# A change to a kernel

A Trainium2 kernel in raw Bass. Each change is traced through the code before it is run; then its result is given, and at the end why.

## The inputs

From the reference program:

~~~python
D_MODEL = 1024
BATCH = 1
SEQ = 128
DEPTH = 2
DEC_BATCH = 1
DEC_SEQ = 256
PAST_LEN = 128
GRID_W = 64
HEAD_DIM = 64
ATTN_SCALE = HEAD_DIM ** -0.5
H_A = 4
W_A = H_A * HEAD_DIM
RET_CHUNK = 64
GN_EPS = 1e-5
H_B = 6
KV_B = 2
W_B = H_B * HEAD_DIM
KV_W_B = KV_B * HEAD_DIM
WINDOW = 128
BAND_BLOCK = 128
ROPE_BASE = 10000.0
H_C = 6
W_C = H_C * HEAD_DIM
NA_ROWS = 8
NA_COLS = 16
NA_QBLK = 16
NA_KCOLS = 32
MIX_WIDTH = W_A + W_B + W_C
SPLIT_POINTS = (W_A, 2 * W_A, 3 * W_A, 4 * W_A, 4 * W_A + W_B, 4 * W_A + W_B + KV_W_B,
                4 * W_A + W_B + 2 * KV_W_B, 4 * W_A + W_B + 2 * KV_W_B + W_C,
                4 * W_A + W_B + 2 * KV_W_B + 2 * W_C)
IN_WIDTH = 4 * W_A + W_B + 2 * KV_W_B + 3 * W_C
N_EXPERTS = 64
TOP_K = 6
N_GROUPS = 8
TOPK_GROUPS = 4
D_EXPERT = 256
D_SHARED = 256
ROUTE_SCALE = 2.5
MOE_BLOCK = 128
ALPHA = (2 * DEPTH) ** 0.25
BETA = (8 * DEPTH) ** -0.25
LN_EPS = 1e-5
NEG_INF = -1e30
~~~

The reference program's inputs, by name, type and shape:

~~~text
x_prompt: float32 [1, 128, 1024]
x_sample: float32 [1, 256, 1024]
state_ret_fwd: float32 [1, 2, 4, 64, 64]
state_ret_bwd: float32 [1, 2, 4, 64, 64]
cache_win_k: float32 [1, 2, 2, 128, 64]
cache_win_v: float32 [1, 2, 2, 128, 64]
cache_na_k: float32 [1, 2, 6, 128, 64]
cache_na_v: float32 [1, 2, 6, 128, 64]
c: float32 [1, 1024]
c_ctx: float32 [1024]
w_in: float32 [2, 1024, 2816]
w_out: float32 [2, 1024, 1024]
ret_decay_fwd: float32 [2, 4]
ret_decay_bwd: float32 [2, 4]
ret_gn_g: float32 [2, 256]
ret_gn_b: float32 [2, 256]
win_sink: float32 [2, 6]
na_rpb: float32 [2, 6, 15, 31]
w_mod: float32 [2, 1024, 6144]
b_mod: float32 [2, 6144]
ln1_g: float32 [2, 1024]
ln1_b: float32 [2, 1024]
ln2_g: float32 [2, 1024]
ln2_b: float32 [2, 1024]
w_router: float32 [2, 1024, 64]
b_router: float32 [2, 64]
w_expert_gu: float32 [2, 64, 1024, 512]
w_expert_down: float32 [2, 64, 256, 1024]
w_shared_gu: float32 [2, 1024, 512]
w_shared_down: float32 [2, 256, 1024]
~~~

## The kernel

This version passes the check below. Parts that the changes do not touch are left out, as marked.

~~~python
import numpy as np
import concourse.bass as bass
from concourse import mybir
from contextlib import ExitStack
F32 = mybir.dt.float32
F32R = mybir.dt.float32r
I32 = mybir.dt.int32
ALU = mybir.AluOpType
ACT = mybir.ActivationFunctionType
AX = mybir.AxisListType
P = 128
DM = 1024
KD = DM // P
DEPTH = 2
TILES = 3
TOK = TILES * P
HD = 64
CH = 512
W_IN = 2816
QA, KA, VA, GA, QB, KB, VB, QC, KC, VC = 0, 256, 512, 768, 1024, 1408, 1536, 1664, 2048, 2432
H_A, H_B, H_C = 4, 6, 6
SCALE = HD ** -0.5
ALPHA = float((2 * DEPTH) ** 0.25)
EPS = 1e-5
# ... lines 25 to 27 left out
E = 64
# ... lines 29 to 32 left out
NG = 4
ND = 2
UN = 4
MODC = 6 * DM // CH
# ... lines 37 to 44 stand in the diff
    p = np.arange(P)[:, None]
# ... lines 46 to 60 left out
    c0 = np.clip(qc - 8, 0, 48)
# ... lines 62 to 80 left out
    put("empty", np.tile([1.0 * FAR, 1.0 * FAR, 0.0], E)[None, :])
# ... lines 82 to 88 stand in the diff
    names += [("qkT", b) for b in range(15)] + [("kctxT", 0), ("kctxT", 1)]
    for h in range(H_A):
# ... lines 91 to 104 left out
    names += [("sgu", t) for t in range(TILES)]
    for t in range(TILES):
        names += [("shT", t), ("sy", t, 0), ("sy", t, 1)]
# ... lines 108 to 115 stand in the diff
    soft = [(m, t, h) for t in range(TILES) for m in "BC" for h in (0, 3)]
    with ExitStack() as ctx:
        begins = {}
        def sb(name, cols, dt=F32, rows=P):
# ... lines 120 to 122 left out
        def rounded(name, base, cols, at=0):
# ... lines 124 to 127 left out
        ring = [sb(f"ring{i}", KD * CH) for i in range(NG)]
# ... lines 129 to 131 left out
        rows = sb("rows", DM)
        condT = sb("condT", KD * 2)[:].rearrange("p (k c) -> p k c", c=2)
# ... lines 134 to 136 left out
        psum = [ctx.enter_context(nc.psum_tensor(f"bank{i}", [P, 512], F32)) for i in range(8)]
# ... lines 138 to 140 left out
        class Carve:
            def __init__(self, base, at=0):
                self.base, self.at = base, at
            def __call__(self, n):
                self.at += n
                assert self.at <= self.base.shape[1], self.at
# ... lines 147 to 154 stand in the diff
        qkT = c(15 * TOK).rearrange("p (b t) -> p b t", b=15)
        c = Carve(A, TILES * DM)
        xg = [c(DM), c(DM)]
# ... lines 158 to 162 left out
        table = c(TILES * E * 3).rearrange("p (t e v) -> p t e v", t=TILES, e=E)
# ... lines 164 to 177 left out
        gn = c(2 * 256)
# ... lines 179 to 188 left out
        down = [c(2 * DM).rearrange("p (k n) -> p k n", k=2) for _ in range(ND)]
        gateb = c(2 * DM).rearrange("p (c d) -> p c d", c=2)
        lnb = c(2 * DM).rearrange("p (r d) -> p r d", r=2)
# ... lines 192 to 216 left out
        slot_idx = sb("slot_idx", 2 * (E + 2), I32)[:].rearrange("p (v e) -> p v e", v=2)
        slot_w = sb("slot_w", E)
        now_idx = [sb(f"now_idx{i}", 1, I32) for i in range(4)]
        c = Carve(cmisc)
# ... lines 221 to 228 stand in the diff
                ("cst_loaded", "tokens_loaded", "cond_loaded", "cond_turned", "cond_done", "far_set"))
            blk0 = c0.enter_context(nc.Block())
            @blk0.sync
            def _(sp):
# ... lines 233 to 235 left out
                sp.dma_start(cond[0:KD, :], a["c_ctx"].rearrange("(k p) -> k p", p=P)).then_inc(cond_loaded, 16)
                sp.dma_start(cond[KD:2 * KD, :], a["c"][0].rearrange("(k p) -> k p", p=P)).then_inc(cond_loaded, 16)
# ... lines 238 to 254 left out
        with ExitStack() as lctx:
            l = lctx.enter_context(nc.Fori(0, DEPTH))
            def at_layer(name):
                return a[name][bass.ds(l, 1)]
# ... lines 259 to 261 left out
            def sem(name):
                layer_sems.append(lctx.enter_context(nc.semaphore(name)))
                return layer_sems[-1]
            full = [sem(f"bank_full{i}") for i in range(8)]
            free = [sem(f"bank_free{i}") for i in range(8)]
            ring_ready = [sem(f"ring_ready{i}") for i in range(NG)]
# ... lines 268 to 274 stand in the diff
            bias_loaded, bias_masked = sem("bias_loaded"), sem("bias_masked")
            small_ready, gn_ready = sem("small_ready"), sem("gn_ready")
            dneg_ready, softplus_ready, lg_ready = sem("dneg_ready"), sem("softplus_ready"), sem("lg_ready")
            act_step = sem("act_step")
            decay_raw, decay_cut, decay_ready = sem("decay_raw"), sem("decay_cut"), sem("decay_ready")
            pa_ready, zeta_ready, kz_ready = sem("pa_ready"), sem("zeta_ready"), sem("kz_ready")
            qx_raw, qx_ready, state_ready = sem("qx_raw"), sem("qx_ready"), sem("state_ready")
            var_ready, root_ready, gate_ready, ya_written = sem("var_ready"), sem("root_ready"), sem("gate_ready"), sem("ya_written")
            neg_ready, sinkx_ready, exp_done = sem("neg_ready"), sem("sinkx_ready"), sem("exp_done")
            probT_ready, y_written, yT_ready = sem("probT_ready"), sem("y_written"), sem("yT_ready")
            b_ready, x_ready, lvar_ready, lroot_ready = sem("b_ready"), sem("x_ready"), sem("lvar_ready"), sem("lroot_ready")
            wr_loaded, xm_saved, score_ready, mask_ready = sem("wr_loaded"), sem("xm_saved"), sem("score_ready"), sem("mask_ready")
            most_ready, xg_zeroed = sem("most_ready"), sem("xg_zeroed")
            table_empty, entries_ready, entries_sent, table_loaded = (
# ... lines 289 to 295 stand in the diff
                        ("slots_ready", "gathered0", "gathered1", "xT_full", "xT_ready",
# ... lines 297 to 299 left out
            MAIN, OVER = pass_sems("main"), pass_sems("over")
# ... lines 301 to 306 left out
            def done(eng, name):
                b, n = groups[name]
                eng.wait_ge(full[b], n + 1)
                return psum[b]
            def give(ins, name):
                ins.then_inc(free[groups[name][0]], 1)
# ... lines 313 to 315 left out
            soft_of = {g: s for g, s in enumerate(soft)}
            last_c1 = max(g for g, s in enumerate(soft) if s[:2] == ("C", 1))
            ring_base = [(CHUNKS - i + NG - 1) // NG for i in range(NG)]
# ... lines 319 to 328 stand in the diff
                        done(sp, last_use[n - NG])
# ... lines 330 to 341 stand in the diff
                        for name, w in (("ret_gn_g", 256), ("ret_gn_b", 256), ("b_router", E), ("win_sink", H_B),
# ... lines 343 to 349 stand in the diff
                        kv = kctx.rearrange("p (h d) -> p h d", d=HD)
# ... lines 351 to 361 left out
                def load_bias(t):
                    rp = at_layer("na_rpb")
                    for rr in range(2):
                        r = 2 * t + 1 - rr
# ... lines 366 to 386 stand in the diff
                sp.wait_ge(yT_ready, 8)
                sp.wait_ge(caches_stored, 64)
                sp.wait_ge(states_stored, 32)
                sp.dma_start(down[0], at_layer("w_shared_down").rearrange("a (k p) n -> p (a k) n", p=P)).then_inc(down_ready[0], 16)
                sp.dma_start(wr, at_layer("w_router").rearrange("a (k p) e -> p (a k) e", p=P)).then_inc(wr_loaded, 16)
# ... lines 392 to 423 left out
                sp.dma_start(scratch_x.rearrange("(t p) d -> p t d", p=P), xm).then_inc(xm_saved, 16)
                expert_loads(MAIN, 0)
                sp.wait_ge(most_ready, 1)
                with sp.If(sp.value_load(most[0:1, 0:1], min_val=0, max_val=TOK) > P):
                    sp.wait_ge(MAIN["pass_done"], 1)
                    expert_loads(OVER, 0)
                    sp.wait_ge(OVER["pass_done"], 1)
                    expert_loads(OVER, 1)
# ... lines 432 to 445 stand in the diff
                ident, flip, ones, before = const("ident"), const("flip"), const("ones"), const("before")
                def begin(name):
                    assert next(turn) == name, name
                    b, n = groups[name]
                    if n > 0:
                        pe.wait_ge(free[b], n)
                    return psum[b]
                def end(ins, name):
                    ins.then_inc(full[groups[name][0]], 1)
# ... lines 455 to 463 stand in the diff
                    for c_ in range(2):
                        for f in range(2):
                            spread(("m", which, c_, f, 0), sc + c_, CH * f, CH)
# ... lines 467 to 472 left out
                def turn_x(which):
                    for t in range(TILES):
                        for g in range(2):
                            name = ("xT", which, t, g)
                            bank = begin(name)
# ... lines 478 to 499 stand in the diff
                        ins = pe.matmul(bank[:, 0:cols], xmT[:, k, P * t:P * t + P], w[:, k, 0:cols],
                                        start=(k == 0), stop=(k == KD - 1))
# ... lines 502 to 505 left out
                for b, col in enumerate(qk_cols):
                    bank = begin(("qkT", b))
                    for t in range(TILES):
                        src = ksw[:, t, :] if col is None else h[:, t, col:col + P]
# ... lines 510 to 527 left out
                for hh in range(H_A):
# ... lines 529 to 534 left out
                    for t in (1, 2):
# ... lines 536 to 538 left out
                        for r in range(2):
# ... lines 540 to 545 stand in the diff
                    for hh in range(H_A):
# ... lines 547 to 578 left out
                def mix(g):
# ... lines 580 to 582 left out
                    for i in range(3):
                        bank = begin(("pT", g, i))
# ... lines 585 to 590 stand in the diff
                        pe.wait_ge(probT_ready, 3 * g + i + 1)
# ... lines 592 to 599 left out
                    end(ins, ("pv", g))
# ... lines 601 to 608 stand in the diff
                for b, col in enumerate(y_cols):
                    bank = begin(("yT", b))
# ... lines 611 to 616 stand in the diff
                    for t in range(TILES):
                        w = chunk(MODC + INC + n)
# ... lines 619 to 711 left out
                with pe.If(pe.value_load(most[0:1, 0:1], min_val=0, max_val=TOK) > P):
# ... lines 713 to 718 stand in the diff
                def link(ins):
# ... lines 720 to 736 stand in the diff
                dec = small[:, DEC:DEC + 8]
                link(dve.tensor_scalar(dneg, dec, -1.0, None, ALU.mult))
# ... lines 739 to 741 left out
# ... lines 742 to 747 stand in the diff
                            tiles = (0,) if c_ == 0 else (1, 2)
# ... lines 749 to 753 left out
                            dve.wait_ge(free[groups[("m", which, c_, f, 0)][0]], groups[("m", which, c_, f, 0)][1] + 1)
# ... lines 755 to 761 left out
                for i, (n, t) in enumerate(HG):
                    if i % 2 == 0:
                        cols = min(CH, W_IN - CH * n)
# ... lines 765 to 770 left out
                r1, r2, r3, r4 = (rt[:, 256 * i:256 * i + 256].rearrange("p (h d) -> p h d", h=8) for i in range(4))
# ... lines 772 to 853 left out
                def weigh(g):
# ... lines 855 to 865 left out
                    dve.sem_inc(free[groups[("pv", g)][0]], 1)
                    dve.sem_inc(y_written, 1)
                for g in range(len(soft) + 1):
                    if g < len(soft):
# ... lines 870 to 901 stand in the diff
                dve.wait_ge(score_ready, 1)
                link(dve.tensor_tensor(sel[:, :, 0:E], score, small[:, 0:E].unsqueeze(1).to_broadcast([P, TILES, E]), ALU.add))
# ... lines 904 to 950 left out
                dve.sem_inc(free[groups[("pos",)][0]], 1)
                dve.tensor_copy(most[:, 0:1], wsum[:, 4:5]).then_inc(most_ready, 1)
                def shared_tail(t):
                    bank = done(dve, ("shT", t))
                    link(dve.tensor_copy(shT, bank[:, 0:2 * P].rearrange("p (k t) -> p k t", k=2)))
                    dve.sem_inc(free[groups[("shT", t)][0]], 1)
                    dve.sem_inc(shT_ready, 1)
                    dve.wait_ge(xm_saved, 16)
# ... lines 959 to 964 stand in the diff
                    if t >= 2:
                        done(dve, ("shT", t - 2))
                    link(dve.tensor_tensor(hid_s[t % 2], sg_s[t], bank[:, F:2 * F], ALU.mult))
                    dve.sem_inc(free[groups[("sgu", t)][0]], 1)
# ... lines 969 to 974 stand in the diff
                    if p:
                        dve.wait_ge(MAIN["pass_done"], 1)
                    if q:
                        dve.wait_ge(S["pass_done"], q)
                    else:
                        dve.sem_inc(S["hid_ready"], 2)
# ... lines 981 to 989 stand in the diff
# ... lines 990 to 993 left out
                        dve.tensor_copy(ys[s][:, CH:DM], psum[6][:, :]).then_inc(S["ys_ready"], 1)
                    def low_weights(it, i, j):
                        dve.wait_ge(S["wh_ready"], it * (2 * UN) + (2 * (b + i) + j + 1))
                        half = slice(4 * j, 4 * j + 4)
                        dve.tensor_tensor(w_lo[i % UN][:, half, :], ring_view(i % UN)[:, half, :], w_hi[j].bitcast(F32), ALU.subtract).then_inc(S["wl_ready"], 1)
# ... lines 999 to 1031 left out
                with dve.If(dve.value_load(most[0:1, 0:1], min_val=0, max_val=TOK) > P):
# ... lines 1033 to 1057 stand in the diff
                act.activation(lg, lg, ACT.Ln, bias=1.0).then_inc(softplus_ready, 1)
                bank = done(act, ("gn",))
                give(act.activation(gn, bank[:, :], ACT.Copy), ("gn",))
                act.wait_ge(free[groups[("gn",)][0]], groups[("gn",)][1] + 1)
                act.sem_inc(gn_ready, 1)
# ... lines 1063 to 1072 left out
                for i, (n, t) in enumerate(HG):
                    if i % 2 == 1:
                        cols = min(CH, W_IN - CH * n)
# ... lines 1076 to 1084 left out
                for r, ramp in enumerate(("from_start", "from_end")):
                    for hh in range(H_A):
                        p0 = 64 * (hh % 2)
                        act.activation(qx[p0:p0 + 64, r, hh // 2, :], const(ramp)[p0:p0 + 64, :], ACT.Exp,
                                       scale=lg[p0:p0 + 64, 4 * r + hh:4 * r + hh + 1]).then_inc(act_step, 1)
                act.wait_ge(act_step, 11)
                act.sem_inc(qx_raw, 1)
                for hh in range(H_A):
                    if hh:
                        act.wait_ge(decay_ready, hh)
                    act.activation(decay_f, const("absdiff"), ACT.Exp, scale=lg[:, hh:hh + 1]).then_inc(decay_raw, 1)
                    act.activation(decay_b, const("absdiff"), ACT.Exp, scale=lg[:, 4 + hh:5 + hh]).then_inc(decay_raw, 1)
                    if hh == 0:
                        for g, n in ((0, 4), (1, 1)):
                            bank = done(act, ("kctxT", g))
                            give(act.activation(kctxT[:, 4 * g:4 * g + n, :], bank[:, 0:P * n].rearrange("p (b k) -> p b k", b=n),
                                                ACT.Copy), ("kctxT", g))
                            act.wait_ge(free[groups[("kctxT", g)][0]], groups[("kctxT", g)][1] + 1)
# ... lines 1103 to 1110 stand in the diff
                        nk = P if t == 0 else 3 * P
                        for i in range(3):
                            bank = done(act, ("pT", g - 1, i))
                            give(act.activation(probT[:, i, 0:nk], bank[:, 0:nk], ACT.Copy), ("pT", g - 1, i))
                            act.wait_ge(free[groups[("pT", g - 1, i)][0]], groups[("pT", g - 1, i)][1] + 1)
                            act.sem_inc(probT_ready, 1)
                    if g < len(soft):
# ... lines 1118 to 1120 left out
                        for i in range(3):
                            c_ = 3 * g + i
# ... lines 1123 to 1125 left out
                        if m == "B":
                            act.wait_ge(sinkx_ready, sum(s[0] == "B" for s in soft[:g + 1]))
                            act.activation(sinke[:, 3 * g:3 * g + 3], sinkx[:, 3 * g:3 * g + 3], ACT.Exp).then_inc(act_step, 1)
                            act.wait_ge(act_step, 11 + sum(s[0] == "B" for s in soft[:g + 1]))
                        for i in range(3):
# ... lines 1131 to 1136 stand in the diff
                    act.wait_ge(free[groups[("yT", b)][0]], groups[("yT", b)][1] + 1)
# ... lines 1138 to 1144 stand in the diff
                        for f in range(2):
                            bank = done(act, ("b", which, r, f))
                            dst = (gateb[:, r, :] if r < 2 else lnb[:, r - 2, :])[:, CH * f:CH * f + CH]
# ... lines 1148 to 1157 stand in the diff
                act.activation(score, bank[:, 0:TILES * E].rearrange("p (t e) -> p t e", t=TILES), ACT.Sigmoid).then_inc(score_ready, 1)
                act.wait_ge(score_ready, 1)
                act.sem_inc(free[groups[("logit",)][0]], 1)
# ... lines 1161 to 1203 left out
                with act.If(act.value_load(most[0:1, 0:1], min_val=0, max_val=TOK) > P):
# ... lines 1205 to 1213 stand in the diff
                    pool.wait_ge(bias_loaded, 32 * H_C * (t + 1))
                    nm = const("na_mask").unsqueeze(1).to_broadcast([P, H_C, 256])
                    pool.tensor_tensor(nab, nab, nm, ALU.add).then_inc(bias_masked, 1)
                mask_bias(0)
                for hh in range(H_A):
                    pool.wait_ge(decay_raw, 2 * hh + 2)
                    pool.affine_select(out=decay_f, in_=decay_f, compare_op=ALU.is_ge, fill=0.0, base=-P,
                                       pattern=[[1, TOK]], channel_multiplier=-1)
# ... lines 1222 to 1227 stand in the diff
                    pool.indirect_dma_start(slots, bass.IndirectOffsetOnAxis(ap=place_i[:, j:j + 1], axis=0),
# ... lines 1229 to 1231 left out
                pool.dma_start(table.rearrange("p t e v -> p t (e v)"), slots.rearrange("(t p e) v -> p t (e v)", p=P, e=E)).then_inc(table_loaded, 16)
# ... lines 1233 to 1238 left out
                def expert_pass(S, q):
# ... lines 1240 to 1278 left out
                    pool.sem_inc(S["pass_done"], 1)
                expert_pass(MAIN, 0)
                pool.wait_ge(most_ready, 1)
                with pool.If(pool.value_load(most[0:1, 0:1], min_val=0, max_val=TOK) > P):
                    expert_pass(OVER, 0)
# ... lines 1284 to 1289 stand in the diff
            nc.gpsimd.dma_reset(range(numbers[0], numbers[-1] + 1))
# ... lines 1291 to 1324 left out
~~~

## The check

Each version is built for the chip and then run in the instruction-level simulator with its race detector on. The run must end, and the outputs must be finite and agree with the reference within bounds. A version can fail by a data race, a semaphore race, a deadlock, NaN or inf, wrong values, a read of memory that it has not written, or a refusal by the build. The simulator fills memory that was never written with NaN and refuses most reads of bytes that still belong to an earlier tile.

## Change 1, to the kernel above

~~~diff
--- before.py
+++ after.py
@@ -37,8 +37,9 @@
 INC = (W_IN + CH - 1) // CH
 OUTC = DM // CH
 CHUNKS = MODC + INC + OUTC + 1
-NROW = 17
-LN_ROW, SMALL_ROW = 12, 16
+EARLY = 4
+LATE = MODC - EARLY
+LN_ROW, SMALL_ROW, BIAS_ROW, LATE_ROW, OUT_ROW = 4, 8, 32, 64, 96
 SINK, DEC = 64, 70
 CONSTS = {}
 def constants():
@@ -82,7 +83,7 @@
     return np.ascontiguousarray(np.concatenate(parts, 1))
 NCONST = constants().shape[1] - 3 * E
 def psum_groups():
-    names = [("mod", n) for n in range(MODC)] + [("small",), ("gn",)]
+    names = [("mod", n) for n in range(EARLY)] + [("small",), ("gn",)]
     names += [("m", 0, c, f, w) for c in range(2) for f in range(2) for w in range(2)]
     names += [("xT", 0, t, g) for t in range(TILES) for g in range(2)]
     names += [("h", n, t) for n in range(INC) for t in range(TILES)]
@@ -108,8 +109,11 @@
     uses = [0] * 8
     out = {}
     for n, name in enumerate(names):
-        out[name] = (n % 8, uses[n % 8])
-        uses[n % 8] += 1
+        out[name] = (n % 7, uses[n % 7])
+        uses[n % 7] += 1
+    for n in range(EARLY, MODC):
+        out[("mod", n)] = (7, uses[7])
+        uses[7] += 1
     return out, names, uses
 def build(nc, a, o):
     groups, order, bank_uses = psum_groups()
@@ -147,8 +151,7 @@
                 return self.base[:, self.at - n:self.at]
         c = Carve(A)
         xm = c(TILES * DM).rearrange("p (t d) -> p t d", t=TILES)
-        raw, bmod, stage0, stage1 = c(DM), c(DM), c(CH), c(CH)
-        stage = [stage0, stage1]
+        stage = [rows[OUT_ROW:OUT_ROW + 2, CH * i:CH * i + CH] for i in range(2)]
         cond = c(P)
         c = Carve(A)
         h = c(TILES * W_IN).rearrange("p (t d) -> p t d", t=TILES)
@@ -221,8 +224,11 @@
         lg, dneg, small, zeta = c(8), c(8), c(80), c(8)
         mx, neg, den, sinkx, sinke, recip = c(36), c(36), c(36), c(36), c(36), c(36)
         mean, var = c(12), c(12)
-        bn, bnag, rstd = c(12), c(2), c(1)
-        mod_row = {"sh1": 0, "sc1": 2, "g1": 4, "sh2": 6, "sc2": 8, "g2": 10}
+        bn, bnag, rstd, shift = c(12), c(2 * TILES), c(TILES), c(TILES)
+        mod_row = {"sh1": 0, "sc1": 2, "g1": LATE_ROW, "sh2": LATE_ROW + 2, "sc2": LATE_ROW + 4, "g2": LATE_ROW + 6}
+        def mod_dst(n):
+            r = 2 * (n // 2) if n < EARLY else LATE_ROW + 2 * (n // 2) - EARLY
+            return rows[r:r + 2, CH * (n % 2):CH * (n % 2) + CH]
         with ExitStack() as c0:
             cst_loaded, tokens_loaded, cond_loaded, cond_turned, cond_done, far_set = (
                 c0.enter_context(nc.semaphore(n)) for n in
@@ -268,7 +274,7 @@
             down_ready = [sem(f"down_ready{i}") for i in range(ND)]
             dve_step = sem("dve_step")
             stage_ready, stage_sent = sem("stage_ready"), [sem("stage_sent0"), sem("stage_sent1")]
-            rows_loaded, bmod_loaded, rows_ready = sem("rows_loaded"), sem("bmod_loaded"), sem("rows_ready")
+            rows_loaded, bmod_loaded = sem("rows_loaded"), sem("bmod_loaded")
             xm_ready, xmT_ready = sem("xm_ready"), sem("xmT_ready")
             h_dve, h_act, rope_done, qkT_ready = sem("h_dve"), sem("h_act"), sem("rope_done"), sem("qkT_ready")
             ctx_loaded, kctxT_ready = sem("ctx_loaded"), sem("kctxT_ready")
@@ -289,7 +295,9 @@
                 sem("table_empty"), sem("entries_ready"), sem("entries_sent"), sem("table_loaded"))
             ssilu_done, shid_ready, shT_ready = sem("ssilu_done"), sem("shid_ready"), sem("shT_ready")
             caches_stored, states_stored, experts_done = sem("caches_stored"), sem("states_stored"), sem("experts_done")
-            back = [sem("rows_back0"), sem("rows_back1")]
+            back = [sem(f"rows_back{t}") for t in range(TILES)]
+            x_pool, rows_summed, shift_ready, normal_ready, scaled_ready = (
+                sem("x_pool"), sem("rows_summed"), sem("shift_ready"), sem("normal_ready"), sem("scaled_ready"))
             idx_seen = sem("idx_seen")
             def pass_sems(tag):
                 return {n: sem(f"{n}_{tag}") for n in
@@ -319,10 +327,15 @@
             down_base = [1, 0]
             def ring_view(i):
                 return ring[i][:].rearrange("p (k n) -> p k n", k=KD)
+            rr = [ring[i][:].rearrange("p (k d) -> p k d", d=DM) for i in range(NG)]
+            back_in = [[(rr[0], 0, 4), (rr[1][:, 0:2, :], 4, 2)],
+                       [(rr[2], 0, 4), (rr[3][:, 0:2, :], 4, 2)],
+                       [(rr[1][:, 2:4, :], 0, 2), (rr[3][:, 2:4, :], 2, 2), (down[0], 4, 2)]]
+            back_rows = [[dst[:, j, :] for dst, k0, n in back_in[t] for j in range(n)] for t in range(TILES)]
             @blk.sync
             def _(sp):
-                last_use = ([("mod", i) for i in range(MODC)] + [("h", i, 2) for i in range(INC)] +
-                            [("y", i, 2) for i in range(OUTC)] + [("sgu", 2)])
+                last_use = ([("mod", i) for i in range(EARLY)] + [("h", i, 2) for i in range(INC)] +
+                            [("mod", i) for i in range(EARLY, MODC)] + [("y", i, 2) for i in range(OUTC)] + [("sgu", 2)])
                 def load_chunk(n, src, w=CH):
                     s = n % NG
                     if n >= NG:
@@ -330,12 +343,11 @@
                     sp.dma_start(ring_view(s)[:, :, 0:w], src).then_inc(ring_ready[s], 16)
                 def chunks(name):
                     return at_layer(name).rearrange("a (k p) n -> p (a k) n", p=P)
-                for i in range(MODC):
+                for i in range(EARLY):
                     load_chunk(i, chunks("w_mod")[:, :, CH * i:CH * i + CH])
                     if i == 1:
-                        bm = at_layer("b_mod").rearrange("a (r d) -> (a r) d", r=6)
-                        for c_ in range(2):
-                            sp.dma_start(bmod[c_:12:2, :], bm).then_inc(bmod_loaded, 16)
+                        sp.dma_start(rows[BIAS_ROW:BIAS_ROW + 6, :], at_layer("b_mod").rearrange("a (r d) -> (a r) d", r=6)
+                                     ).then_inc(bmod_loaded, 16)
                         for r, name in enumerate(("ln1_g", "ln1_b", "ln2_g", "ln2_b")):
                             sp.dma_start(rows[LN_ROW + r:LN_ROW + r + 1, :], at_layer(name)).then_inc(rows_loaded, 16)
                         at = 0
@@ -343,7 +355,7 @@
                                         ("ret_decay_fwd", H_A), ("ret_decay_bwd", H_A)):
                             sp.dma_start(rows[SMALL_ROW:SMALL_ROW + 1, at:at + w], at_layer(name)).then_inc(rows_loaded, 16)
                             at += w
-                    if i == 5:
+                    if i == 3:
                         at, n = CONSTS["empty"]
                         for t in range(TILES):
                             sp.dma_start(slots.rearrange("(t p e) v -> t p (e v)", p=P, e=E)[t], a["consts"][:, at:at + n]).then_inc(table_empty, 16)
@@ -366,21 +378,31 @@
                         for hh in range(H_C):
                             src = bass.AP(rp.tensor, rp.offset + (hh * 15 * 31 + (7 - r) * 31 + 15 - 63), [[1, 64], [31, 4], [1, 64]])
                             sp.dma_start(nab[64 * rr:64 * rr + 64, hh, :].rearrange("p (r c) -> p r c", r=4), src).then_inc(bias_loaded, 16)
-                load_bias(0)
+                def load_late(i):
+                    n = EARLY + i
+                    load_chunk(EARLY + INC + i, chunks("w_mod")[:, :, CH * n:CH * n + CH])
                 for i in range(INC):
                     w = min(CH, W_IN - CH * i)
-                    load_chunk(MODC + i, chunks("w_in")[:, :, CH * i:CH * i + w], w)
-                for i in range(OUTC):
-                    load_chunk(MODC + INC + i, chunks("w_out")[:, :, CH * i:CH * i + CH])
+                    load_chunk(EARLY + i, chunks("w_in")[:, :, CH * i:CH * i + w], w)
+                    if i == 3:
+                        load_bias(0)
+                for i in range(4):
+                    load_late(i)
                 sp.wait_ge(h_dve, h_on_dve)
                 sp.wait_ge(h_act, h_on_act)
                 for name, col, nh in (("new_win_k", KB, 2), ("new_win_v", VB, 2), ("new_na_k", KC, 6), ("new_na_v", VC, 6)):
                     sp.dma_start(of_layer(o, name).rearrange("h p d -> p h d"),
                                  h[:, 0, col:col + nh * HD].rearrange("p (h d) -> p h d", d=HD)).then_inc(caches_stored, 16)
+                load_late(4)
+                load_late(5)
                 sp.wait_ge(state_ready, 1)
                 for r, name in enumerate(("new_fwd", "new_bwd")):
                     sp.dma_start(of_layer(o, name).rearrange("h d e -> d h e"),
                                  stout[0:64, 256 * r:256 * r + 256].rearrange("p (h e) -> p h e", h=H_A)).then_inc(states_stored, 16)
+                load_late(6)
+                load_late(7)
+                for i in range(OUTC):
+                    load_chunk(MODC + INC + i, chunks("w_out")[:, :, CH * i:CH * i + CH])
                 done(sp, ("s", last_c1, 2))
                 load_bias(1)
                 load_chunk(CHUNKS - 1, chunks("w_shared_gu"))
@@ -432,14 +454,11 @@
                     sp.nop()
                 sp.wait_ge(experts_done, 1)
                 for t in range(TILES):
-                    if t == 2:
-                        sp.wait_ge(x_ready, 4)
                     src = scratch_y.rearrange("(t p k) d -> t p k d", p=P, k=TOPK)[t]
-                    s = 2 * (t % 2)
-                    sp.dma_start(ring[s][:].rearrange("p (k d) -> p k d", d=DM), src[:, 0:4, :]).then_inc(back[t % 2], 16)
-                    sp.dma_start(ring[s + 1][:].rearrange("p (k d) -> p k d", d=DM)[:, 0:2, :], src[:, 4:6, :]).then_inc(back[t % 2], 16)
-                for s in range(2):
-                    sp.wait_ge(back[s], 64 - 32 * s)
+                    for dst, k0, n in back_in[t]:
+                        sp.dma_start(dst, src[:, k0:k0 + n, :]).then_inc(back[t], 16)
+                for t in range(TILES):
+                    sp.wait_ge(back[t], 16 * len(back_in[t]))
             @blk.tensor
             def _(pe):
                 turn = iter(order)
@@ -455,9 +474,10 @@
                 def chunk(n):
                     pe.wait_ge(ring_ready[n % NG], 16 * (n // NG + 1))
                     return ring_view(n % NG)
-                def spread(name, row, c0, n, k=16):
+                def spread(name, row, c0, n, k=8):
                     bank = begin(name)
-                    end(pe.matmul(bank[:, 0:n], ident[0:k, row:row + 1].to_broadcast([k, P]), rows[0:k, c0:c0 + n],
+                    lo = LATE_ROW if row >= LATE_ROW else 0
+                    end(pe.matmul(bank[:, 0:n], ident[lo:lo + k, row:row + 1].to_broadcast([k, P]), rows[lo:lo + k, c0:c0 + n],
                                   start=True, stop=True), name)
                 def spread_mod(which):
                     sc, sh = (mod_row["sc1"], mod_row["sh1"]) if which == 0 else (mod_row["sc2"], mod_row["sh2"])
@@ -478,22 +498,39 @@
                             for k in range(4):
                                 ins = pe.transpose(bank[:, P * k:P * k + P], xm[:, t, P * (4 * g + k):P * (4 * g + k + 1)], ident)
                             end(ins, name)
-                for n in range(MODC):
-                    w = chunk(n)
+                def modulation(n, c_, k0, bank):
+                    w = ring_view(c_ % NG)
+                    for k in (k0, k0 + 1):
+                        pe.matmul(bank[0:2, :], condT[:, k, :], w[:, k, :], start=(k == 0), stop=False)
+                    if k0 + 2 == KD:
+                        r = BIAS_ROW + n // 2
+                        end(pe.matmul(bank[0:2, :], ident[BIAS_ROW:BIAS_ROW + 6, r:r + 1].to_broadcast([6, 2]),
+                                      rows[BIAS_ROW:BIAS_ROW + 6, CH * (n % 2):CH * (n % 2) + CH], start=False, stop=True), ("mod", n))
+                def late_step(i):
+                    n, k0 = EARLY + i // 4, 2 * (i % 4)
+                    if k0 == 0:
+                        chunk(EARLY + INC + i // 4)
+                        if i:
+                            pe.wait_ge(free[7], i // 4)
+                    modulation(n, EARLY + INC + i // 4, k0, psum[7])
+                for n in range(EARLY):
+                    chunk(n)
                     bank = begin(("mod", n))
-                    for k in range(KD):
-                        ins = pe.matmul(bank[0:2, :], condT[:, k, :], w[:, k, :], start=(k == 0), stop=(k == KD - 1))
-                    end(ins, ("mod", n))
-                pe.wait_ge(rows_ready, 1)
+                    if n == 0:
+                        pe.wait_ge(bmod_loaded, 16)
+                    for k0 in range(0, KD, 2):
+                        modulation(n, n, k0, bank)
+                for s in range(2):
+                    pe.wait_ge(stage_sent[s], 16 * (EARLY // 2))
                 pe.wait_ge(rows_loaded, 160)
-                spread(("small",), SMALL_ROW, 512, E + 14, 17)
-                spread(("gn",), SMALL_ROW, 0, 512, 17)
+                spread(("small",), SMALL_ROW, 512, E + 14, 9)
+                spread(("gn",), SMALL_ROW, 0, 512, 9)
                 spread_mod(0)
                 pe.wait_ge(xm_ready, 1)
                 turn_x(0)
                 pe.wait_ge(xmT_ready, 6)
                 for n, t in HG:
-                    w = chunk(MODC + n)
+                    w = chunk(EARLY + n)
                     cols = min(CH, W_IN - CH * n)
                     bank = begin(("h", n, t))
                     for k in range(KD):
@@ -540,6 +577,8 @@
                             ins = pe.matmul(out, qx[p0:p0 + 64, r, g, P * (t - 1):P * t], s0[p0:p0 + 64, r, g, :],
                                             start=False, stop=(r == 1))
                     end(ins, ("oA", hh))
+                    late_step(2 * hh)
+                    late_step(2 * hh + 1)
                 bank = begin(("state",))
                 pe.wait_ge(kz_ready, 1)
                 for r in range(2):
@@ -585,6 +624,8 @@
                         for j in range(nb):
                             ins = pe.transpose(bank[:, P * j:P * j + P], prob[:, i, P * j:P * j + P], ident)
                         end(ins, ("pT", g, i))
+                    if g < len(soft) - 1:
+                        late_step(2 * H_A + 2 * g + 3)
                     bank = begin(("pv", g))
                     for i in range(3):
                         hh = h0 + i
@@ -601,8 +642,11 @@
                 for g in range(len(soft) + 1):
                     if g < len(soft):
                         scores(g)
+                        late_step(2 * H_A + 2 * g)
                     if g:
                         mix(g - 1)
+                    else:
+                        late_step(2 * H_A + 1)
                 pe.wait_ge(y_written, len(soft))
                 pe.wait_ge(ya_written, 1)
                 y_cols = [QA, QA + P, QB, QB + P, QB + 2 * P, QC, QC + P, QC + 2 * P]
@@ -611,6 +655,8 @@
                     for t in range(TILES):
                         ins = pe.transpose(bank[:, P * t:P * t + P], h[:, t, col:col + P], ident)
                     end(ins, ("yT", b))
+                for s in range(2):
+                    pe.wait_ge(stage_sent[s], 16 * (MODC // 2))
                 spread_norm(0)
                 pe.wait_ge(yT_ready, 8)
                 for n in range(OUTC):
@@ -713,6 +759,12 @@
                     expert_pass(OVER, 0)
                     expert_pass(OVER, 1)
                     pe.nop()
+                for t in range(TILES):
+                    pe.wait_ge(back[t], 16 * len(back_in[t]))
+                    for f in range(2):
+                        for k in range(3):
+                            ins = pe.matmul(psum[2 * t + f][:, :], ident, back_rows[t][k][:, CH * f:CH * f + CH], start=(k == 0), stop=(k == 2))
+                    ins.then_inc(rows_summed, 1)
             @blk.vector
             def _(dve):
                 steps = [0]
@@ -720,17 +772,13 @@
                     steps[0] += 1
                     ins.then_inc(dve_step, 1)
                     dve.wait_ge(dve_step, steps[0])
-                for n in range(MODC):
+                for n in range(EARLY):
                     bank = done(dve, ("mod", n))
                     if n >= 2:
                         dve.wait_ge(stage_sent[n % 2], 16 * (n // 2))
-                    dve.tensor_copy(stage[n % 2][0:2, :], bank[0:2, :]).then_inc(stage_ready, 1)
+                    dve.tensor_copy(stage[n % 2], bank[0:2, :]).then_inc(stage_ready, 1)
                     dve.wait_ge(stage_ready, n + 1)
                     dve.sem_inc(free[groups[("mod", n)][0]], 1)
-                dve.wait_ge(bmod_loaded, 32)
-                for s in range(2):
-                    dve.wait_ge(stage_sent[s], 16 * MODC // 2)
-                dve.tensor_tensor(rows[0:12, :], raw[0:12, :], bmod[0:12, :], ALU.add).then_inc(rows_ready, 1)
                 bank = done(dve, ("small",))
                 link(dve.tensor_copy(small[:, 0:E + 14], bank[:, 0:E + 14]))
                 dve.sem_inc(free[groups[("small",)][0]], 1)
@@ -742,6 +790,10 @@
                 dve.tensor_tensor(lg, zeta, lg, ALU.subtract).then_inc(lg_ready, 1)
                 def modulate(which):
                     for c_ in range(2):
+                        if which and c_ == 0:
+                            dve.wait_ge(x_pool, 1)
+                        if which and c_ == 1:
+                            dve.wait_ge(x_ready, 2)
                         for f in range(2):
                             bank = done(dve, ("m", which, c_, f, 0))
                             cols = slice(CH * f, CH * f + CH)
@@ -870,32 +922,39 @@
                         peak(g)
                     if g:
                         weigh(g - 1)
-                def norm(which, t, source):
+                def statistics(t, source):
                     c_ = 0 if t == 0 else 1
                     z = xm[:, t, :]
-                    source(z, gateb[:, c_, :])
+                    source(t, z, gateb[:, c_, :])
                     link(dve.scalar_tensor_tensor(out=z, in0=x[:, t, :], scalar=ALPHA, in1=z, op0=ALU.mult, op1=ALU.add))
                     for f in range(2):
                         ins = dve.bn_stats(bn[:, 6 * f:6 * f + 6], z[:, CH * f:CH * f + CH])
                     link(ins)
-                    link(dve.bn_aggr(bnag, bn))
-                    dve.tensor_scalar(rstd, bnag[:, 1:2], EPS, None, ALU.add).then_inc(lvar_ready, 1)
+                    link(dve.bn_aggr(bnag[:, 2 * t:2 * t + 2], bn))
+                    dve.tensor_scalar(rstd[:, t:t + 1], bnag[:, 2 * t + 1:2 * t + 2], EPS, None, ALU.add).then_inc(lvar_ready, 1)
+                def scale_shift(which, t):
                     dve.wait_ge(lroot_ready, TILES * which + t + 1)
-                    link(dve.reciprocal(rstd, rstd))
-                    link(dve.tensor_scalar(z, z, bnag[:, 0:1], rstd, ALU.subtract, ALU.mult))
-                    link(dve.tensor_tensor(z, z, lnb[:, 0, :], ALU.mult))
-                    dve.tensor_tensor(x[:, t, :], z, lnb[:, 1, :], ALU.add).then_inc(x_ready, 1)
+                    link(dve.reciprocal(rstd[:, t:t + 1], rstd[:, t:t + 1]))
+                    dve.tensor_scalar(shift[:, t:t + 1], bnag[:, 2 * t:2 * t + 1], rstd[:, t:t + 1], -1.0, ALU.mult, ALU.mult).then_inc(shift_ready, 1)
+                def norm(which, source):
+                    for t in range(TILES):
+                        statistics(t, source)
+                        if t:
+                            scale_shift(which, t - 1)
+                    scale_shift(which, TILES - 1)
+                    for t in range(1, TILES):
+                        dve.wait_ge(normal_ready, TILES * which + t + 1)
+                        link(dve.tensor_tensor(xm[:, t, :], xm[:, t, :], lnb[:, 0, :], ALU.mult))
+                        dve.tensor_tensor(x[:, t, :], xm[:, t, :], lnb[:, 1, :], ALU.add).then_inc(x_ready, 1)
                 dve.wait_ge(caches_stored, 64)
                 dve.wait_ge(b_ready, 8)
-                for t in range(TILES):
-                    def from_psum(z, g, t=t):
-                        for n in range(OUTC):
-                            bank = done(dve, ("y", n, t))
-                            cols = slice(CH * n, CH * n + CH)
-                            link(dve.tensor_tensor(z[:, cols], bank[:, :], g[:, cols], ALU.mult))
-                            dve.sem_inc(free[groups[("y", n, t)][0]], 1)
-                    norm(0, t, from_psum)
-                dve.wait_ge(x_ready, TILES)
+                def from_psum(t, z, g):
+                    for n in range(OUTC):
+                        bank = done(dve, ("y", n, t))
+                        cols = slice(CH * n, CH * n + CH)
+                        link(dve.tensor_tensor(z[:, cols], bank[:, :], g[:, cols], ALU.mult))
+                        dve.sem_inc(free[groups[("y", n, t)][0]], 1)
+                norm(0, from_psum)
                 modulate(1)
                 link(dve.memset(sel[:, :, E:E + 2], BIG))
                 link(dve.memset(grp[:, :, 8:12], BIG))
@@ -959,6 +1018,10 @@
                     for f in range(2):
                         bank = done(dve, ("sy", t, f))
                         give(dve.tensor_copy(xm[:, t, CH * f:CH * f + CH], bank[:, :]), ("sy", t, f))
+                def take_slots(S, p):
+                    dve.wait_ge(table_loaded, 16)
+                    dve.tensor_copy(slot_idx[:, :, 0:E], table[:, p, :, 0:2].rearrange("p e v -> p v e"))
+                    dve.tensor_copy(slot_w[:], table[:, p, :, 2]).then_inc(S["slots_ready"], 1)
                 for t in range(TILES):
                     bank = done(dve, ("sgu", t))
                     dve.wait_ge(ssilu_done, t + 1)
@@ -969,6 +1032,7 @@
                     dve.sem_inc(shid_ready, 1)
                     if t:
                         shared_tail(t - 1)
+                take_slots(MAIN, 0)
                 shared_tail(TILES - 1)
                 def expert_pass(S, q, p):
                     b, bx = q * E, q * (E + 1)
@@ -981,9 +1045,8 @@
                         dve.sem_inc(S["hT_ready"], 1)
                         dve.sem_inc(S["ys_ready"], 1)
                         dve.sem_inc(S["xT_ready"], 1)
-                    dve.wait_ge(table_loaded, 16)
-                    dve.tensor_copy(slot_idx[:, :, 0:E], table[:, p, :, 0:2].rearrange("p e v -> p v e"))
-                    dve.tensor_copy(slot_w[:], table[:, p, :, 2]).then_inc(S["slots_ready"], 1)
+                    if p:
+                        take_slots(S, p)
                     dve.wait_ge(S["slots_ready"], q + 1)
                     def rows_out(it, i):
                         s = i % 2
@@ -1033,25 +1096,32 @@
                     expert_pass(OVER, 0, 1)
                     expert_pass(OVER, 1, 2)
                     dve.nop()
-                for t in range(TILES):
-                    def from_rows(z, g, t=t):
-                        s = 2 * (t % 2)
-                        dve.wait_ge(back[t % 2], 32 * (t // 2 + 1))
-                        r4 = ring[s][:].rearrange("p (k d) -> p k d", d=DM)
-                        r2 = ring[s + 1][:].rearrange("p (k d) -> p k d", d=DM)
-                        for k in range(4):
-                            link(dve.tensor_tensor(z, z, r4[:, k, :], ALU.add))
-                        for k in range(2):
-                            link(dve.tensor_tensor(z, z, r2[:, k, :], ALU.add))
-                        link(dve.tensor_tensor(z, z, g, ALU.mult))
-                    norm(1, t, from_rows)
-                dve.wait_ge(x_ready, 2 * TILES)
+                def from_rows(t, z, g):
+                    dve.wait_ge(back[t], 16 * len(back_in[t]))
+                    for k in (3, 4, 5):
+                        link(dve.tensor_tensor(z, z, back_rows[t][k], ALU.add))
+                    dve.wait_ge(rows_summed, t + 1)
+                    for f in range(2):
+                        cols = slice(CH * f, CH * f + CH)
+                        ins = dve.tensor_tensor(z[:, cols], z[:, cols], psum[2 * t + f][:, :], ALU.add)
+                    link(ins)
+                    link(dve.tensor_tensor(z, z, g, ALU.mult))
+                norm(1, from_rows)
+                dve.wait_ge(x_ready, 4)
+                dve.wait_ge(x_pool, 2)
             @blk.scalar
             def _(act):
-                for n in range(MODC):
+                for n in range(EARLY):
                     act.wait_ge(stage_ready, n + 1)
-                    r = 2 * (n // 2)
-                    act.dma_start(raw[r:r + 2, CH * (n % 2):CH * (n % 2) + CH], stage[n % 2][0:2, :]).then_inc(stage_sent[n % 2], 16)
+                    act.dma_start(mod_dst(n), stage[n % 2]).then_inc(stage_sent[n % 2], 16)
+                def late_rows(i):
+                    n = EARLY + i
+                    bank = done(act, ("mod", n))
+                    act.wait_ge(stage_sent[n % 2], 16 * (n // 2))
+                    act.activation(stage[n % 2], bank[0:2, :], ACT.Copy).then_inc(stage_ready, 1)
+                    act.wait_ge(stage_ready, n + 1)
+                    act.sem_inc(free[7], 1)
+                    act.dma_start(mod_dst(n), stage[n % 2]).then_inc(stage_sent[n % 2], 16)
                 act.wait_ge(dneg_ready, 1)
                 act.activation(lg, dneg, ACT.Exp).then_inc(act_step, 1)
                 act.wait_ge(act_step, 1)
@@ -1103,8 +1173,10 @@
                             act.sem_inc(kctxT_ready, 1)
                 act.wait_ge(h_dve, h_on_dve)
                 act.activation(h[:, :, GA:GA + 256], h[:, :, GA:GA + 256], ACT.Silu).then_inc(gate_ready, 1)
+                late_rows(0)
                 act.wait_ge(var_ready, 1)
                 act.activation(var, var, ACT.Sqrt).then_inc(root_ready, 1)
+                late_rows(1)
                 for g in range(len(soft) + 1):
                     if g:
                         m, t, h0 = soft[g - 1]
@@ -1131,6 +1203,8 @@
                             name = ("s", g, i)
                             act.wait_ge(free[groups[name][0]], groups[name][1] + 1)
                         act.sem_inc(exp_done, 1)
+                    if g % 2 == 1:
+                        late_rows((g + 3) // 2)
                 for b in range(8):
                     bank = done(act, ("yT", b))
                     give(act.activation(xmT[:, b, :], bank[:, 0:TOK], ACT.Copy), ("yT", b))
@@ -1138,7 +1212,8 @@
                     act.sem_inc(yT_ready, 1)
                 def norm_rows(which):
                     if which:
-                        act.wait_ge(x_ready, TILES)
+                        act.wait_ge(x_ready, 2)
+                        act.wait_ge(x_pool, 1)
                     else:
                         act.wait_ge(states_stored, 32)
                     for r in range(4):
@@ -1148,10 +1223,18 @@
                             give(act.activation(dst, bank[:, :], ACT.Copy), ("b", which, r, f))
                             act.wait_ge(free[groups[("b", which, r, f)][0]], groups[("b", which, r, f)][1] + 1)
                             act.sem_inc(b_ready, 1)
+                def norm(which):
+                    for t in range(TILES + 1):
+                        if t < TILES:
+                            act.wait_ge(lvar_ready, TILES * which + t + 1)
+                            act.activation(rstd[:, t:t + 1], rstd[:, t:t + 1], ACT.Sqrt).then_inc(lroot_ready, 1)
+                        if t:
+                            s = t - 1
+                            act.wait_ge(shift_ready, TILES * which + t)
+                            act.activation(xm[:, s, :], xm[:, s, :], ACT.Identity, scale=rstd[:, s:s + 1], bias=shift[:, s:s + 1]
+                                           ).then_inc(normal_ready, 1)
                 norm_rows(0)
-                for t in range(TILES):
-                    act.wait_ge(lvar_ready, t + 1)
-                    act.activation(rstd, rstd, ACT.Sqrt).then_inc(lroot_ready, 1)
+                norm(0)
                 norm_rows(1)
                 turned(1)
                 bank = done(act, ("logit",))
@@ -1205,9 +1288,7 @@
                     expert_pass(OVER, 0)
                     expert_pass(OVER, 1)
                     act.nop()
-                for t in range(TILES):
-                    act.wait_ge(lvar_ready, TILES + t + 1)
-                    act.activation(rstd, rstd, ACT.Sqrt).then_inc(lroot_ready, 1)
+                norm(1)
             @blk.gpsimd
             def _(pool):
                 def mask_bias(t):
@@ -1222,6 +1303,12 @@
                     pool.affine_select(out=decay_b, in_=decay_b, compare_op=ALU.is_ge, fill=0.0, base=P,
                                        pattern=[[-1, TOK]], channel_multiplier=1).then_inc(decay_cut, 1)
                 mask_bias(1)
+                def gains(which):
+                    pool.wait_ge(normal_ready, TILES * which + 1)
+                    pool.tensor_tensor(xm[:, 0, :], xm[:, 0, :], lnb[:, 0, :], ALU.mult).then_inc(scaled_ready, 1)
+                    pool.wait_ge(scaled_ready, which + 1)
+                    pool.tensor_tensor(x[:, 0, :], xm[:, 0, :], lnb[:, 1, :], ALU.add).then_inc(x_pool, 1)
+                gains(0)
                 pool.wait_ge(table_empty, 16 * TILES)
                 pool.wait_ge(entries_ready, 1)
                 for j in range(TILES * TOPK):
@@ -1284,6 +1371,7 @@
                     expert_pass(OVER, 1)
                     pool.nop()
                 pool.sem_inc(experts_done, 1)
+                gains(1)
             bctx.close()
             numbers = sorted(x.num for x in layer_sems)
             assert numbers == list(range(numbers[0], numbers[-1] + 1))
~~~

### Trace

1. Hunks in order.
 - Constants: `EARLY = 4`, `LATE_ROW = 64`, `BIAS_ROW = 32`, `OUT_ROW = 96`.
 - `psum_groups`: banks 0-6 rotate, and bank 7 serves `("mod", 4..11)`.
 - `stage` moves into `rows[96:98]`; `raw` and `bmod` go.
 - `bnag`, `rstd`, `shift` add 9 columns to `cmisc`.
 - Semaphores: `rows_ready` goes; a third `back`, `x_pool`, `rows_summed`, `shift_ready`, `normal_ready`, `scaled_ready` come.
 - SP: new `back_in`, `last_use`, load order and final loads.
 - PE: bias by matmul, `late_step`, final row sums.
 - DVE: split norm, `take_slots` moved.
 - ACT: `late_rows`, normalise. Pool: `gains`.

2. Rows. Early `mod_dst(n)` gives rows 0,0,2,2. For n=4, 6, 8, 10 it gives 64, 66, 68, 70, matching `mod_row`. LN rows are 4-7 and the small row is 8. `spread` with k=8 and a row below `LATE_ROW` reads rows 0-7; the small and gn ones read rows 0-8. Row 8 is written for 256+256+64+6+4+4 = 590 columns, and 512+78 = 590 are read. `rows_loaded` needs 10*16 = 160. Every row in a contraction is written first: PE waits `stage_sent[s]` at 32, and at 96 (six DMAs per parity) before `spread_norm(0)`.

3. Bias. `ident[32:38, r:r+1]` with r = 32+n//2 picks `b_mod` row n//2. Both operands start at partition 32, a legal row tile; the late spread starts at 64 with K=8. `bmod_loaded` is incremented once by 16 and PE waits 16. The group starts at k=0 and stops on the bias matmul. Could the K=6 matmul collide with the K=128 one in the same bank? The Trainium skill's PSUM page warns about different row tiles of one tiling mode; a K=128 matmul occupies all row groups, so the two cannot run side by side.

4. Staging. DVE copies `bank[0:2]` to partitions 96-97, and ACT does the same later; both starts are quadrant boundaries. For n=2, `stage_sent[0]` must be 16; for n=4, 32; for n=10, 80. One DMA per parity is in flight, so no increment of another DMA can stand in. `stage_ready` is counted by DVE to 4, then by ACT from 5; ACT had waited for 4 first.

5. Coverage by `late_step`. The four oA heads give 0..7. Then g=0 gives 8, 9; g=1 gives 10 and, in `mix(0)`, 11; g=11 gives 30 and, in `mix(10)`, 31. That is 32 steps, eight chunks of four, in order. ACT handles 0, 1, then g=1,3,...,11 give 2..7.

6. Does bank 7 deadlock? Step 4 (hh=2) needs `free[7]` 1 from `late_rows(0)`, which needs step 3 (hh=1). ACT reaches it after its decay loop, whose last trip needs `decay_ready` 3; the intermediate lines are left out, but nothing printed ties that to PE past hh=2. Step 8 needs `late_rows(1)`, behind `var_ready`; oA(3) was issued before. Middle: step 16 at g=4 needs `late_rows(3)`, at ACT g=3, which needs step 15 in `mix(2)`, PE iteration 3. Last: step 28 at g=10 needs `late_rows(6)` at ACT g=9, which needs step 27 in `mix(8)`. Each wait points backwards.

7. Ring order. Chunks: 0-3, 4-9 for w_in, 10-17 late, 18-19 out, 20 shared; `last_use` has 4+6+8+2+1 = 21 entries. Chunk 14 waits mod 4, 16 waits mod 6, 18 waits mod 8, 19 waits mod 9 (step 23, `mix(6)` in iteration 7). Then `load_bias(1)` follows. Is it late for g=10, the first tile-2 C group? Iteration 7 does not need it, so SP gets there. Chunk 20 waits mod 10, finished in iteration 9. `load_bias(0)` now follows chunk 7, which needs only mod 3, well ahead of g=6, the first tile-1 C group.

8. Seven banks in rotation. In the softmax loop s(0) takes a..a+2, s(1) a+3..a+5, pT(0) a+6, a, a+1, pv(0) a+2, s(2) a+3..a+5. An s holder is freed by the exp, a pT holder by ACT's copy into `probT`, and a pv holder by the weigh. The six y groups fit in seven. sgu, shT, sy: sy(1,0) reuses sgu(0), shT(2) reuses sgu(2), both freed. The naming lines of the retention groups are left out.

9. Norm. DVE runs statistics 0, 1, scale 0, statistics 2, scale 1, scale 2. ACT runs sqrt 0, sqrt 1, normalise 0, sqrt 2, normalise 1, normalise 2. `scale_shift(0)` waits `lroot_ready` 1, already possible; normalise 0 waits `shift_ready` 1. The value is z*rstd + (-mean*rstd), the same as before. The reciprocal is linked before the shift reads it. DVE takes tiles 1, 2 at `normal_ready` 2, 3 (5, 6 second time); Pool takes tile 0 at 1 (4).

10. Can Pool and DVE clash on `x` or `xm`? Tile 0 of x was last read in DVE's linked statistics, ahead of `shift_ready`, ACT and Pool. `modulate(1)` overwrites `xm` tile 0 after `x_pool` 1, tiles 1 and 2 after `x_ready` 2. `norm_rows(1)` overwrites `gateb` and `lnb` after both counts. Pool's own multiply-to-add dependency waits `scaled_ready`. Operands are SBUF only. Totals at the end are `x_ready` 4 and `x_pool` 2, as waited.

11. `take_slots(MAIN, 0)` earlier: Pool may gather from `scratch_x` once `slots_ready` rises. `shared_tail(0)` and `(1)` already waited `xm_saved` 16, so the order survives. `table_loaded` depends on Pool's scatters, and `entries_ready` appears to precede; OVER passes call it with p=1, 2.

12. Final sum. t=0 uses ring0 and half ring1; t=1 ring2 and half ring3; t=2 the upper halves and `down[0]`: six disjoint rows each. Waits are 32, 32, 48. PE adds rows 0-2 into banks 2t, 2t+1; DVE adds rows 3-5, then waits `rows_summed` t+1. Could PE overwrite an expert bank still being read? `back[t]` follows `experts_done`, after Pool's whole passes, whose ys output rests on those reads; the intermediate expert lines are left out.

13. Space. `cmisc` use: 104+216+24+12+2+1 = 359 before, 368 after. The line giving its width is left out, so a bound assertion can be neither closed nor claimed.

14. No fault stands. The riskiest new access is PE's final write of banks 0-5, closed by `pe.wait_ge(back[t], 16 * len(back_in[t]))` behind `sp.wait_ge(experts_done, 1)`. The remaining doubt is unseen lines: the retention bank order, `cmisc` width and other `x_ready` users. The expectation is a pass.

Verdict before the run: it passes the check (chance of passing: 77 in 100).

### Result

The version passed the check.

## Why change 1 passed

A near version deadlocked:

~~~text
DeadlockException: Deadlock detected!
simulate(): machine quiescent with 18 timeline(s) still parked — deadlock:
  Core 0: PE waits for ACT, ACT waits for PE.
  The program has branches, so an instruction said to be still to come may never run.
  Core 0: PE is stuck at I-1404 (Matmult, kernel.py:504): bank_free7 (Sem121) is 2 and must be >= 3. ACT I-5297 (EventSemaphore, just before kernel.py:1124) adds 1 on each pass of its loop, and ACT is stuck in that loop at I-5342; 7 more instructions would add to it.
[cut]
~~~

From that version to this one:

~~~diff
--- before.py
+++ after.py
@@ -1204,6 +1204,6 @@
                             act.wait_ge(free[groups[name][0]], groups[name][1] + 1)
                         act.sem_inc(exp_done, 1)
-                    if g % 2 == 0 and g >= 2:
-                        late_rows(g // 2 + 1)
+                    if g % 2 == 1:
+                        late_rows((g + 3) // 2)
                 for b in range(8):
                     bank = done(act, ("yT", b))
~~~

The easiest place to break was the bank-7 handshake between PE and ACT. `late_step(12)` starts a new chunk, so PE runs `pe.wait_ge(free[7], i // 4)` with value 3. It does so in its iteration g=2, after `scores(2)` and before `mix(1)`. The third increment comes from `late_rows(2)`.

In the near version `if g % 2 == 0 and g >= 2` put that call at the end of ACT iteration 2, behind ACT's reads of `("pT", 1, i)`. PE writes those only in `mix(1)`, after the wait. This closes a cycle, and the message shows it: PE stuck with `bank_free7` at 2 and needing 3, ACT stuck inside its loop.

This version calls `late_rows((g + 3) // 2)` when `g % 2 == 1`, so `late_rows(2)` ends ACT iteration 1. It needs step 11, which PE issues in `mix(0)` during its iteration 1, after the three pT transposes. Every later pair follows the same pattern: PE iteration g=4 needs ACT g=3, and g=10 needs ACT g=9.

The rule comes from the code and the message: a freeing increment must not sit behind work that its waiter issues later.

The trace in hindsight. Step 6 decided it, by pairing bank-7 waits with earlier `late_rows` calls. It did not spell out step 12, the wait that failed in the near version, but its middle and last trips (16 and 28) have the same form. Step 3's claim that the K=6 and K=128 matmuls cannot overlap is an inference, and the pass does not settle it for the chip. Steps 6, 8, 11, 12 and 13 lean partly on left-out lines: the decay and retention order, `entries_ready`, the expert passes' reads and the width of `cmisc`. The pass settles these doubts for the build and, on the paths that the run executed, for the simulator.

To carry over. When one engine drains a single PSUM bank inside another engine's pipelined loop, check for each reuse that the draining call stands before any wait on work that the producer issues only after that reuse.
